# Encoder layer: three-branch attention, gated mixing, and convolutional GELU feed-forward

A Trainium2 kernel in raw Bass, and a series of changes to it. Each change is traced through the code, then its result is given.

SP streams weight tiles into a four-slot ring `raw`; the Scalar engine copies each tile to `whi` and Pool subtracts to get the remainder `wlo` (for tiles `B_UP` and `B_UP + 1` both go to `pages` instead), and PE forms each weight product from three float32r matmuls (`triple`). Attention runs over 48 slots, 12 units times 4 query tiles: `qk` makes scores, Vector and Scalar do the softmax, PE turns the probabilities, and `pv` multiplies them with the values. Queries, keys, probabilities and results live in high and low pages of the shared SBUF tensor `pages`, which later phases reuse for mixing and feed-forward. Every engine has its own instruction stream, and counting semaphores such as `w_hi_done`, `w_lo_done`, `tile_used`, `pv_done` and `q_lo_cleared` order them. Gated mixing, the output projection and the feed-forward follow through the same ring.

## The inputs

The reference program's inputs, by name, type and shape:

~~~text
x: float32 [1, 512, 1024]
w_in: float32 [1, 1024, 3840]
lambda_q1: float32 [1, 64]
lambda_k1: float32 [1, 64]
lambda_q2: float32 [1, 64]
lambda_k2: float32 [1, 64]
subln_g: float32 [1, 128]
t5_table: float32 [32, 12]
sinks: float32 [1, 8]
c_rel_table: float32 [1, 320, 8]
w_proj_a: float32 [1, 512, 1024]
w_proj_b: float32 [1, 512, 1024]
w_proj_c: float32 [1, 512, 1024]
w_gate: float32 [1, 1024, 3072]
b_gate: float32 [1, 3072]
w_out: float32 [1, 1024, 1024]
g_pre_mix: float32 [1, 1024]
g_post_mix: float32 [1, 1024]
g_pre_ffn: float32 [1, 1024]
g_post_ffn: float32 [1, 1024]
w_ffn_up: float32 [1, 1024, 5632]
conv_w: float32 [1, 3, 5632]
conv_b: float32 [1, 5632]
w_ffn_down: float32 [1, 2816, 1024]
~~~

## The kernel

This version passes the check below. Parts that the changes do not touch are left out, as marked.

~~~python
import concourse.bass as bass
from concourse import mybir
from contextlib import ExitStack
ALU = mybir.AluOpType
ACT = mybir.ActivationFunctionType
F32 = mybir.dt.float32
F32R = mybir.dt.float32r
P = 128
SEQ, D = 512, 1024
CHUNK = 64
KT = D // P
TT = SEQ // P
FF = 2816
FT = FF // P
A_HEADS, PAIR_HEADS = 4, 8
UNITS = 12
SLOTS = UNITS * TT
RING = 4
SLOT_CUTS = {"A": (0, 5, 11, 17, 24), "C": (0, 5, 10, 16, 24), "B": (0, 6, 11, 17, 24)}
WARM_UP = (28, 16)
EPS, SUB_EPS = 1e-6, 1e-5
LAM_INIT = 0.2
NEG = -1e30
LOWEST = -3.0e38
BIAS_LEN = SEQ - 1 + CHUNK
REL0 = SEQ - 1
DIAG = SEQ - P
QA, KA, VA, QB, KB, VB, QC, KC, VC = 0, 512, 1024, 1536, 2048, 2176, 2304, 2816, 3328
Y_HI, Y_LO = 0, UNITS
QK_PG, V_PG, PT_PG, K_LAST_PG = 24, 34, 38, 42
Q_LO_PG = Y_HI + 10
MIX_HI, MIX_LO = 24, 32
ACT_HI, ACT_LO = 0, FT
EARLY_PG = 16
N_PAGES = 2 * FT
SC_BANK, PT_BANK, O_BANK, G_BANK = 0, 2, 4, 6
P_PAGE, YTOK_PAGE, BIAS_PAGE = 0, 2, 4
T_ATT = 3 * 9 + 3 * 3 + 2
T_MIX = 4 * KT
T_OUT = KT
T_UP = 2 * FT
T_DOWN = FT
B_MIX = T_ATT
B_OUT = B_MIX + T_MIX
B_UP = B_OUT + T_OUT
B_DOWN = B_UP + T_UP
T_ALL = B_DOWN + T_DOWN
def branch(u):
    return "A" if u < 4 else "C" if u < 8 else "B"
def t5_runs(last):
    def bucket(rel):
        n = abs(rel)
        if n < 8:
            b = n
        else:
            b = 8
            while b < 15 and n * n >= 64 * 2 ** (b - 7):
                b += 1
        return b + (16 if rel > 0 else 0)
    runs = []
    for rel in range(-REL0, last + 1):
        if runs and runs[-1][2] == bucket(rel):
            runs[-1][1] = rel
# ... lines 64 to 88 left out
TILES, STEPS, FINISH = attention_gemms()
QK_TILES = [t for t, (kind, _) in enumerate(TILES) if kind in "qk"]
def split_slot(t):
    return -1 if t < RING else FINISH[t - RING] + 1
def keys_of(u, qt):
    if branch(u) != "B":
        return 0, [(kt, 0, P) for kt in range(qt + 1)]
    if qt == 0:
        return 0, [(0, 0, P)]
    return qt * P - CHUNK, [(qt, 0, P), (qt - 1, CHUNK, CHUNK)]
def bias_index(u, m):
    return u if u < 4 else 4 + 2 * (u - 4) + m
def build_encoder(nc, x, w_in, lambda_q1, lambda_k1, lambda_q2, lambda_k2, subln_g, t5_table, sinks,
# ... lines 102 to 112 left out
    bias_dram = nc.dram_tensor("bias_by_distance", [heads_all, BIAS_LEN], F32, kind="Internal")
    with ExitStack() as ctx:
        def sb(name, shape, dtype=F32):
            return ctx.enter_context(nc.sbuf_tensor(name, shape, dtype))
        def sem(name):
            return ctx.enter_context(nc.semaphore(name))
        raw = sb("ring_raw", [P, RING, 1024])
        whi = sb("ring_hi", [P, RING, 1024], F32R)
        wlo = sb("ring_lo", [P, RING, 1024], F32R)
        u_hi = sb("u_hi", [P, KT, SEQ], F32R)
        u_lo = sb("u_lo", [P, KT, SEQ], F32R)
# ... lines 124 to 153 left out
        psum = ctx.enter_context(nc.psum_tensor("banks", [P, 8, 512], F32))
# ... lines 155 to 165 left out
        bgate_in = wide[0:24, 1, 128:256]
        k8 = [t[:].rearrange("p r (k n) -> p r k n", n=P) for t in (raw, whi, wlo)]
        raw_k, whi_k, wlo_k = k8
        def bank2(t):
            return psum[:, 2 * t:2 * t + 2, :].rearrange("p h n -> p (h n)")
        def turned_tokens(t, done):
            return bank2(TT - 1 - t if done == 0 else t).rearrange("p (k n) -> p k n", n=P)
        def junk(n, t):
            i = 2 * (2 * t + n - 1 if n in (1, 2) else t)
            return pages[:, i:i + 2, :].rearrange("p h n -> p (h n)")
        def split_tile(t):
            if B_UP <= t < B_UP + 2:
                i = EARLY_PG + 4 * (t - B_UP)
                return [pages[:, j:j + 2, :].rearrange("p h n -> p (h n)") for j in (i, i + 2)]
            return whi[:, t % RING, :], wlo[:, t % RING, :]
        def turned_rows(b):
            return psum[:, b, :].rearrange("p (t n) -> p t n", n=P)[:, :, ::-1]
        def tiled(page):
            return page.rearrange("p (t n) -> p t n", n=P)
        def v_page(u, part):
            return V_PG + 2 * ((u if u < 8 else 8) % 2) + part
        def q_page(u, m):
            return QK_PG + 5 * (u % 2) + m
        def q_lo_page(u, m):
            return QK_PG + 5 * (u % 2) + 2 if m == 0 else Q_LO_PG + u % 2
        def k_page(u, m):
            return QK_PG + 5 * (u % 2) + 3 + m
        def k_shared_page(group, part):
            return (QK_PG + 2, K_LAST_PG)[group] + part
        def proj_bank(g):
            return O_BANK + 1 if g == 2 else G_BANK + g % 2
        def half_rows(m):
            return slice(CHUNK * m, CHUNK * (m + 1))
        x_loaded = [sem(f"x_loaded{t}") for t in range(TT)]
        small_loaded = [sem(f"small_loaded{i}") for i in range(9)]
# ... lines 201 to 207 left out
        w_hi_done = sem("w_hi_done")
        w_lo_done = sem("w_lo_done")
        tile_used = sem("tile_used")
        ident_zero = sem("ident_zero")
        ident_done = sem("ident_done")
        mask_done = sem("mask_done")
        mask_b_done = sem("mask_b_done")
        q_lo_cleared = sem("q_lo_cleared")
        probs_cleared = sem("probs_cleared")
        squares = sem("squares")
        mean_done = sem("mean_done")
# ... lines 219 to 270 left out
        def norm_count(n, t):
            return (t + 1, 4 + 2 * t + 1, 4 + 2 * t + 2, 12 + t + 1)[n]
        def y_count(u, half):
            return u + 1 if u < 4 else 4 + 2 * (u - 4) + half + 1
        def y_parts(u, half):
            out = []
            for m in range(2):
                src = m if branch(u) == "C" else (u - 8) // 2
                bank = psum[CHUNK * src:CHUNK * (src + 1), O_BANK + half, :].rearrange("p (t m n) -> p t m n", t=2, m=2)
                out.append((bank[:, :, m, ::-1], slice(CHUNK * m, CHUNK * (m + 1)),
                            slice(2 * P * half, 2 * P * (half + 1))))
            return out
        @block.sync
        def _(sp):
            def load_x(t):
                sp.dma_start(x_tok[:, t, :], x_rows[t]).then_inc(x_loaded[t], 16)
# ... lines 287 to 289 left out
            def load_small():
                sp.dma_start(t5_in, t5_table).then_inc(small_loaded[0], 16)
                sp.dma_start(crel_in, c_rel_table[0].rearrange("(a p) h -> p a h", p=64)).then_inc(small_loaded[1], 16)
                sp.dma_start(conv_in[:, 0:3, :], conv_w[0].rearrange("c (j n) -> j c n", n=P)).then_inc(small_loaded[3], 16)
                sp.dma_start(conv_in[:, 3, :], conv_b[0].rearrange("(j n) -> j n", n=P)).then_inc(small_loaded[4], 16)
                sp.dma_start(bgate_in, b_gate[0].rearrange("(j n) -> j n", n=P)).then_inc(small_loaded[5], 16)
                for i, v in enumerate((lambda_q1, lambda_k1, lambda_q2, lambda_k2)):
                    sp.dma_start(lam_in[:, i, :], v[0].partition_broadcast(P)).then_inc(small_loaded[7], 16)
                sp.dma_start(sink[:], sinks[0].partition_broadcast(P)).then_inc(small_loaded[6], 16)
                sp.dma_start(sub_raw[:], subln_g[0].rearrange("(n a) -> n a", a=1)).then_inc(small_loaded[8], 16)
            def load(t, r, dst, src):
                sp.dma_start(dst[0], src[0]).then_inc(raw_loaded[r], 16)
                sp.dma_start(dst[1], src[1]).then_inc(raw_loaded[r], 16)
            def ring_free(t):
                sp.wait_ge(w_hi_done, t - RING + 1)
                sp.wait_ge(w_lo_done, t - RING + 1)
            def by_k(t, r, src, n=KT):
                h = n // 2
                load(t, r, (raw_k[:, r, 0:h, :], raw_k[:, r, h:n, :]), (src[:, 0:h, :], src[:, h:n, :]))
            def by_row(t, r, src):
                load(t, r, (raw[:, r, 0:512], raw[:, r, 512:1024]), (src[:, 0:512], src[:, 512:1024]))
            def load_bias(b, head):
                pg = BIAS_PAGE + b % 4
                j0 = DIAG - CHUNK if head >= 4 and head < 12 else 0
                j1 = DIAG if j0 else 0
                base = head * BIAS_LEN + REL0 - DIAG - (P - 1)
                sp.dma_start(scratch[0:CHUNK, pg, j1:SEQ],
                              bass.AP(bias_dram, base + j1, [[1, CHUNK], [1, SEQ - j1]]))\
                   .then_inc(bias_loaded[b % 4], 16)
                sp.dma_start(scratch[CHUNK:P, pg, j0:DIAG + CHUNK],
                              bass.AP(bias_dram, base + CHUNK + j0, [[1, CHUNK], [1, DIAG + CHUNK - j0]]))\
                   .then_inc(bias_loaded[b % 4], 16)
            def head_of(u, m):
                return u if u < 4 else 12 + 2 * (u - 4) + m if u < 8 else 4 + 2 * (u - 8) + m
            first = {"A": (QA, KA, VA, 0), "C": (QC, KC, VC, 4), "B": (QB, KB, VB, 8)}
            def load_biases(u):
                sp.wait_ge(biased, 2 * TT * (u - 1))
                for m in range(2):
                    load_bias(bias_index(u, m), head_of(u, m))
            bias_before = {}
            for u in range(4, UNITS - 1):
                bias_before[min(t for t in range(2 * RING, T_ATT) if split_slot(t - RING) >= TT * (u - 1))] = u
            for t, (kind, n) in enumerate(TILES):
                if t == 2 * RING:
# ... lines 334 to 358 left out
                        r = (B_MIX + 4 * j + c) % RING
                        m = i * 2 + j
                        ring_free(t)
                        if c < 2:
                            by_k(t, r, gate_v[:, :, m + 8 * (c + 1), :])
                        elif c == 2:
                            load(t, r, (raw_k[:, r, 0:4, :], raw_k[:, r, 4:8, :]),
                                 (proj_v[0][:, :, m, :], proj_v[2][:, :, m, :]))
                        else:
                            by_k(t, r, proj_v[1][:, :, m, :], 4)
            for k in range(KT):
                ring_free(B_OUT + k)
                by_row(B_OUT + k, (B_OUT + k) % RING, wout_v[:, k, :])
            with sp.Fori(0, FT // 2, 1) as i:
                for j in range(2):
                    for c in range(2):
                        t = i * 4 + (B_UP + 2 * j + c)
                        ring_free(t)
                        by_k(t, (B_UP + 2 * j + c) % RING, up_v[:, :, i * 2 + (j + FT * c), :])
            for k in range(2):
                ring_free(B_DOWN + k)
                by_row(B_DOWN + k, (B_DOWN + k) % RING, down_v[:, k, :])
            with sp.Fori(0, (FT - 2) // 4, 1) as i:
                for j in range(4):
                    t = i * 4 + (B_DOWN + 2 + j)
                    ring_free(t)
                    by_row(t, (B_DOWN + 2 + j) % RING, down_v[:, i * 4 + (2 + j), :])
            for t in range(TT - 1):
                sp.wait_ge(h_done, TT + t + 1)
                sp.dma_start(out_rows[t], x_tok[:, t, :]).then_inc(stored, 16)
            for h in range(2):
                sp.wait_ge(h_done, 2 * TT + h)
                c = slice(h * D // 2, (h + 1) * D // 2)
                sp.dma_start(out_rows[TT - 1][:, c], x_tok[:, TT - 1, c]).then_inc(stored, 16)
            sp.wait_ge(stored, 16 * (TT + 1))
        @block.gpsimd
        def _(pool):
            pool.memset(ident[:], 0.0).then_inc(ident_zero, 1)
            pool.memset(minus_half[:], -0.5).then_inc(ident_zero, 1)
            pool.wait_ge(ident_zero, 1)
            pool.affine_select(out=ident[:], in_=ident[:], compare_op=ALU.not_equal, fill=1.0, base=0,
                               pattern=[[-1, P]], channel_multiplier=1).then_inc(ident_done, 1)
            pool.wait_ge(ident_zero, 2)
            def w_lo(t, r):
                pool.wait_ge(w_hi_done, t + 1)
                pool.tensor_tensor(wlo[:, r, :], raw[:, r, :], whi[:, r, :].bitcast(F32),
                                   ALU.subtract).then_inc(w_lo_done, 1)
            def w_lo_early(t):
                pool.wait_ge(w_hi_done, t + 1)
                hi, lo = split_tile(t)
                pool.tensor_tensor(lo, raw[:, t % RING, :], hi.bitcast(F32), ALU.subtract).then_inc(w_lo_done, 1)
            def rstd(n, t):
                c = norm_count(n, t)
                pool.wait_ge(squares, c)
                pool.tensor_scalar(norm_ms[:, n, t:t + 1], norm_ss[:, n, t:t + 1], 1.0 / D, EPS,
                                   ALU.mult, ALU.add).then_inc(mean_done, 1)
                pool.wait_ge(mean_done, c)
                pool.tensor_tensor(norm_rstd[:, n, t:t + 1], norm_ms[:, n, t:t + 1], minus_half[:, 0:1],
                                   ALU.pow).then_inc(rstd_done, 1)
            def head_norm(u):
                pool.wait_ge(head_sq, TT * (u + 1))
                pool.tensor_scalar(head_ms[:, u % 2, :], head_ss[:, u % 2, :], 1.0 / P, SUB_EPS,
                                   ALU.mult, ALU.add).then_inc(head_mean, 1)
                pool.wait_ge(head_mean, u + 1)
                pool.tensor_tensor(head_rstd[:, u % 2, :], head_ms[:, u % 2, :], minus_half[:],
                                   ALU.pow).then_inc(head_rstd_done, 1)
            rstd(0, 0)
            rstd(0, 1)
            w_lo(0, 0)
            rstd(0, 2)
            rstd(0, 3)
            for t in range(1, RING):
                w_lo(t, t)
            pool.wait_ge(w_lo_done, RING)
            pool.wait_ge(xs_turned, TT)
            pool.memset(scratch[CHUNK:P, BIAS_PAGE:BIAS_PAGE + 4, DIAG + CHUNK:SEQ], NEG).then_inc(mask_done, 1)
            pool.wait_ge(mask_done, 1)
            for s in range(SLOTS):
                u, qt = divmod(s, TT)
                for t in range(T_ATT + RING):
                    if split_slot(t) == s and t >= RING:
                        w_lo(t, t % RING)
                if qt == 1 and 1 <= u <= 4:
                    head_norm(u - 1)
                if s == TT * 8 + 1:
                    pool.wait_ge(pv_done, TT * 8)
                    pool.wait_ge(w_lo_done, sum(split_slot(t) <= s for t in range(T_ATT + RING)))
                    pool.memset(pages[0:CHUNK, PT_PG:PT_PG + 4, P:2 * P].bitcast(F32), 0.0).then_inc(probs_cleared, 1)
                    pool.wait_ge(probs_cleared, 1)
                if s in (TT * 7, TT * 8):
                    h = s // TT - 7
                    pool.wait_ge(biased, 2 * s)
                    pool.wait_ge(w_lo_done, sum(split_slot(t) <= s for t in range(T_ATT + RING)))
                    pool.memset(scratch[0:CHUNK, BIAS_PAGE + 2 * h:BIAS_PAGE + 2 * h + 2, DIAG - CHUNK:DIAG], NEG)\
                        .then_inc(mask_b_done, 1)
                    pool.wait_ge(mask_b_done, h + 1)
            for t in range(RING):
                if split_slot(T_ATT + t) == SLOTS:
                    w_lo(T_ATT + t, (T_ATT + t) % RING)
            with pool.Fori(0, (B_UP - B_MIX - RING) // 4, 1) as i:
                for j in range(4):
                    w_lo(i * 4 + (B_MIX + RING + j), (B_MIX + RING + j) % RING)
            for t in range(TT):
                if t == 0:
                    w_lo_early(B_UP)
                rstd(1, t)
                if t == 0:
                    w_lo_early(B_UP + 1)
                if t == TT - 1:
                    w_lo(B_UP + 2, (B_UP + 2) % RING)
                rstd(2, t)
            w_lo(B_UP + 3, (B_UP + 3) % RING)
            rest = T_ALL - B_UP - RING
            with pool.Fori(0, rest // 4, 1) as i:
                for j in range(4):
                    w_lo(i * 4 + (B_UP + RING + j), (B_UP + RING + j) % RING)
            for t in range(T_ALL - rest % 4, T_ALL):
                w_lo(t, t % RING)
            for t in range(TT - 1):
                rstd(3, t)
            t, c = TT - 1, norm_count(3, TT - 1)
            ms = norm_ms[:, 3, t:t + 1]
            pool.wait_ge(squares, c)
            pool.tensor_scalar(ms, norm_ss[:, 3, t:t + 1], 1.0 / D, EPS, ALU.mult, ALU.add).then_inc(mean_done, 1)
            pool.wait_ge(squares, c + 1)
            pool.wait_ge(mean_done, c)
            pool.tensor_scalar(last_ss[:], last_ss[:], 1.0 / D, ms, ALU.mult, ALU.add).then_inc(mean_done, 1)
            pool.wait_ge(mean_done, c + 1)
            pool.tensor_tensor(norm_rstd[:, 3, t:t + 1], last_ss[:], minus_half[:, 0:1], ALU.pow)\
                .then_inc(rstd_done, 1)
        @block.scalar
        def _(act):
            def w_hi(t, r, n):
                act.wait_ge(raw_loaded[r], 32 * (n + 1))
                act.copy(whi[:, r, :], raw[:, r, :]).then_inc(w_hi_done, 1)
            def w_hi_at(t):
                if t >= RING:
                    act.wait_ge(tile_used, t - RING + 1)
                w_hi(t, t % RING, t // RING)
            def square(n, t, src, width=D):
                act.activation(junk(n, t)[:, 0:width], src, ACT.Square, accum_out=norm_ss[:, n, t:t + 1]).then_inc(squares, 1)
            def u_high(t, done):
                act.wait_ge(xs_turned, done + t + 1)
                act.copy(u_hi[:, :, t * P:(t + 1) * P], turned_tokens(t, done)).then_inc(u_hi_done, 1)
# ... lines 503 to 573 left out
            def y_high_a(u):
                act.wait_ge(y_turned, u + 1)
                act.wait_ge(lam_done, 3)
                act.activation(tiled(pages[:, Y_HI + u, :]), turned_rows(PT_BANK), ACT.Copy,
                               scale=sub_col[:]).then_inc(y_hi, 1)
            def y_high(s):
                u, qt = divmod(s, TT)
                act.wait_ge(pv_done, s + 1)
                for src, rows, to in y_parts(u, qt // 2):
                    last = act.copy(pages[rows, Y_HI + u, to].rearrange("p (t n) -> p t n", t=2), src)
                last.then_inc(y_hi, 1)
            for s in range(SLOTS):
# ... lines 586 to 588 left out
                act.wait_ge(negmax_done, s + 1)
                n = P * (qt + 1) if branch(u) != "B" else P + CHUNK * (qt > 0)
                for m in range(2):
                    sp_m = scratch[:, P_PAGE + m, 0:n]
# ... lines 593 to 597 left out
                if qt == 2 and 1 <= u <= 4:
                    y_high_a(u - 1)
                split_now = [t for t in range(RING, T_ATT + RING) if split_slot(t) == s]
                for t in split_now[:1]:
                    w_hi_at(t)
# ... lines 603 to 609 left out
                if s > 4 * TT and qt % 2 == 0:
                    y_high(s - 1)
                for g in range(3, T_ATT):
                    if FINISH[g] == s:
                        proj_out(g)
            probs_high(SLOTS - 1)
            y_high(SLOTS - 1)
            for t in range(RING):
                if split_slot(T_ATT + t) == SLOTS:
                    w_hi_at(T_ATT + t)
            def mix_unit(m, i, j):
                first = B_MIX + 4 * j
# ... lines 622 to 636 left out
            def ds(v):
                return slice(v, v + 1) if isinstance(v, int) else bass.ds(v, 1)
            act.wait_ge(biased, 2 * SLOTS)
            act.wait_ge(probs_turned, SLOTS)
# ... lines 641 to 652 left out
            for t in range(B_UP, B_UP + 2):
                act.wait_ge(raw_loaded[t % RING], 32 * (t // RING + 1))
                act.copy(split_tile(t)[0], raw[:, t % RING, :]).then_inc(w_hi_done, 1)
            def sq_out(t):
                if t < TT - 1:
                    act.wait_ge(wout_done, t + 1)
                else:
                    act.wait_ge(tile_used, B_OUT + KT)
                square(1, t, bank2(t))
            def sq_h(t):
                act.wait_ge(h_done, t + 1)
                square(2, t, x_tok[:, t, :])
# ... lines 665 to 685 left out
                        act.wait_ge(act_lo, f - 1)
                    act.activation(wide[:, 4 + 2 * j + c, :], psum[:, 2 * j + c, :], ACT.Identity,
                                   scale=cols[:, 88:132][:, ds(f + FT * c)],
                                   bias=cols[:, 132:176][:, ds(f + FT * c)]).then_inc(taps, 1)
                    w_hi(t, (first + c) % RING, n + 1)
                act.wait_ge(conv, f * 5 + 2)
                act.activation(wide[:, 4 + 2 * j, :], wide[:, 4 + 2 * j, :], ACT.Gelu_apprx_tanh).then_inc(gelu_done, 1)
                act.wait_ge(conv, f * 5 + 5)
                act.copy(pages[:, f + ACT_HI, :], wide[:, 4 + 2 * j, :]).then_inc(act_hi, 1)
            for j in range(2):
                ffn_unit(j, None, j)
            with act.Fori(1, FT // 2, 1) as i:
                for j in range(2):
                    ffn_unit(i * 2 + j, i, j)
            act.dma_start(g_post, g_post_ffn[0].partition_broadcast(P)).then_inc(gain_ffn_loaded, 16)
            for t in range(B_DOWN + RING, B_DOWN + RING + 2):
                w_hi_at(t)
            with act.Fori(0, (T_DOWN - RING - 2) // 4, 1) as i:
                for j in range(4):
                    b = B_DOWN + RING + 2 + j
                    act.wait_ge(tile_used, i * 4 + (b - RING + 1))
                    w_hi(None, b % RING, i + b // RING)
            for t in range(TT - 1):
                act.wait_ge(down_done, t + 1)
                square(3, t, bank2(t))
            act.wait_ge(down_done, TT)
            square(3, TT - 1, psum[:, 2 * TT - 2, :], 512)
            act.wait_ge(tile_used, T_ALL)
            act.activation(junk(3, TT - 1)[:, 512:1024], psum[:, 2 * TT - 1, :], ACT.Square, accum_out=last_ss[:])\
               .then_inc(squares, 1)
        @block.vector
        def _(dve):
            sub = ALU.subtract
            def xs(n, t, dst):
                dve.wait_ge(rstd_done, norm_count(n, t))
                dve.scalar_tensor_tensor(out=dst, in0=x_tok[:, t, :], scalar=norm_rstd[:, n, t:t + 1],
                                         in1=g_pre, op0=ALU.mult, op1=ALU.mult).then_inc(xs_done, 1)
            def u_low(t, done):
                dve.wait_ge(u_hi_done, done + t + 1)
                cols_t = slice(t * P, (t + 1) * P)
                dve.tensor_tensor(u_lo[:, :, cols_t], turned_tokens(t, done),
                                  u_hi[:, :, cols_t].bitcast(F32), sub).then_inc(u_lo_done, 1)
            dve.memset(pages[CHUNK:P, QK_PG + 2:QK_PG + 8:5, :].bitcast(F32), 0.0).then_inc(q_lo_cleared, 1)
            dve.memset(pages[0:CHUNK, Q_LO_PG:Q_LO_PG + 2, :].bitcast(F32), 0.0).then_inc(q_lo_cleared, 1)
            dve.wait_ge(small_loaded[2], 16)
            for h in range(2):
                for t in (2 * h, 2 * h + 1):
                    xs(0, t, x_tok[:, t, :])
                for t in (2 * h, 2 * h + 1):
                    u_low(t, 0)
            def tables():
                dve.wait_ge(tables_turned, 1)
                dve.tensor_copy(tab_ab[:], psum[0:12, O_BANK, 0:32]).then_inc(tables_out, 1)
                dve.tensor_copy(cols[:], psum[:, O_BANK, 32:232]).then_inc(tables_out, 1)
                dve.tensor_copy(dist_c[:, REL0 - 256:BIAS_LEN], psum[0:8, O_BANK + 1, 0:BIAS_LEN - REL0 + 256])\
                   .then_inc(tables_out, 1)
                dve.wait_ge(small_loaded[7], 64)
                for i in range(2):
                    dve.tensor_tensor_reduce(lam_in[:, 2 * i, :], lam_in[:, 2 * i, :], lam_in[:, 2 * i + 1, :], 1.0, 0.0,
                                             ALU.mult, ALU.add, lam_dot[:, i:i + 1]).then_inc(lam_dots, 1)
                dve.wait_ge(tables_out, 3)
                for lo, hi, b in t5_runs(CHUNK - 1):
                    last = dve.tensor_copy(dist_ab[:, REL0 + lo:REL0 + hi + 1],
                                           tab_ab[:, b:b + 1].to_broadcast([12, hi - lo + 1]))
                last.then_inc(dist_done, 1)
                dve.tensor_copy(dist_c[:, 0:REL0 - 256],
                                dist_c[:, REL0 - 256:REL0 - 255].to_broadcast([8, REL0 - 256])).then_inc(dist_done, 1)
                dve.wait_ge(lam_exps, 1)
                dve.tensor_tensor(lam_dif[:], lam_exp[:, 1:2], lam_exp[:, 0:1], sub).then_inc(lam_done, 1)
                dve.wait_ge(lam_done, 1)
                dve.tensor_scalar(neg_lam[:], lam_dif[:], -LAM_INIT, None, ALU.add).then_inc(lam_done, 1)
                dve.wait_ge(small_loaded[8], 16)
                dve.tensor_scalar(sub_col[:], sub_raw[:], 1.0 - LAM_INIT, None, ALU.mult).then_inc(lam_done, 1)
                dve.wait_ge(small_loaded[6], 16)
                dve.wait_ge(lam_done, 3)
                dve.wait_ge(mask_done, 1)
            def proj_low(g):
                kind, n = TILES[g]
                src = psum[:, proj_bank(g), :]
                if kind not in "qk":
                    return
                dve.wait_ge(proj_act, g + 1)
                if kind == "q":
                    for m in range(2):
                        if n < 8:
                            hi, lo = pages[half_rows(m), q_page(n, m), :], pages[half_rows(m), q_lo_page(n, m), :]
# ... lines 772 to 789 left out
            def probs_low(s):
# ... lines 791 to 798 left out
                else:
                    for b, (_, p0, nk) in enumerate(blocks):
                        c = slice(b * P, (b + 1) * P)
                        last = dve.tensor_tensor(pages[p0:p0 + nk, PT_PG + 2:PT_PG + 4, c],
                                                 psum[0:nk, PT_BANK:PT_BANK + 2, c],
                                                 pages[p0:p0 + nk, PT_PG:PT_PG + 2, c].bitcast(F32), sub)
                    last.then_inc(probs_lo, 1)
            def y_low_a(u):
                dve.wait_ge(y_hi, u + 1)
                hi, lo = tiled(pages[:, Y_HI + u, :].bitcast(F32)), tiled(pages[:, Y_LO + u, :])
                dve.scalar_tensor_tensor(out=lo, in0=turned_rows(PT_BANK), scalar=sub_col[:],
                                         in1=hi, op0=ALU.mult, op1=sub).then_inc(y_lo, 1)
            def y_low(s):
                u, qt = divmod(s, TT)
                dve.wait_ge(y_hi, y_count(u, qt // 2))
                for src, rows, to in y_parts(u, qt // 2):
                    hi, lo = (pages[rows, page + u, to].rearrange("p (t n) -> p t n", t=2) for page in (Y_HI, Y_LO))
                    last = dve.tensor_tensor(lo, src, hi.bitcast(F32), sub)
                last.then_inc(y_lo, 1)
# ... lines 818 to 832 left out
            def softmax_in(s):
                u, qt = divmod(s, TT)
                k0, blocks = keys_of(u, qt)
                n = sum(b[2] for b in blocks)
                j0 = k0 - qt * P + DIAG
                if s >= 1:
# ... lines 839 to 857 left out
            def softmax_out(s):
# ... lines 859 to 876 left out
                else:
                    n = sum(b[2] for b in keys_of(u, qt)[1])
                    for m in range(2):
                        p_m = scratch[:, P_PAGE + m, 0:n]
                        last = dve.tensor_scalar(p_m, p_m, recip[:, s % 2, m:m + 1], None, ALU.mult)
                    last.then_inc(probs_ready, 1)
            def results(s):
# ... lines 884 to 888 left out
                if qt == 1 and 1 <= u <= 4:
                    yt = scratch[:, YTOK_PAGE + (u - 1) % 2, :].rearrange("p (t n) -> p t n", n=P)
                    dve.wait_ge(head_rstd_done, u)
                    dve.tensor_tensor(yt, yt, head_rstd[:, (u - 1) % 2, :].unsqueeze(2).to_broadcast([P, TT, P]),
                                      ALU.mult).then_inc(head_normed, 1)
                for g in range(3, T_ATT):
                    if FINISH[g] == s and not projection_low_at_once(g):
                        proj_low(g)
            def projection_low_at_once(g):
                return TILES[g][0] == "q" and TILES[g][1] <= 8
            for s in range(SLOTS):
# ... lines 900 to 909 left out
                if qt == 2 and 1 <= u <= 4:
                    y_low_a(u - 1)
                for g in range(3, T_ATT):
                    if FINISH[g] == s and projection_low_at_once(g):
                        proj_low(g)
# ... lines 915 to 921 left out
                def used(c):
                    return first + c + 1 if i is None else i * 8 + (first + c + 1)
# ... lines 924 to 943 left out
            def scale(n, t, dst):
                dve.wait_ge(squares, norm_count(n, t))
                dve.tensor_tensor(dst, bank2(t), g_post, ALU.mult).then_inc(scaled, 1)
            def residual(n, t, src, count, parts=1):
                dve.wait_ge(scaled, count)
                dve.wait_ge(rstd_done, norm_count(n, t))
                for i in range(parts):
                    c = slice(i * D // parts, (i + 1) * D // parts)
                    dve.scalar_tensor_tensor(out=x_tok[:, t, c], in0=src[:, c], scalar=norm_rstd[:, n, t:t + 1],
                                             in1=x_tok[:, t, c], op0=ALU.mult, op1=ALU.add).then_inc(h_done, 1)
            def xs_ffn(t):
                if 1 <= t < TT - 1:
                    dve.wait_ge(xs_turned, TT + t)
                xs(2, t, xs_ffn_page[t])
            def scale_out(t):
                if t >= 1:
                    dve.wait_ge(h_done, t)
                scale(1, t, tmp)
# ... lines 962 to 1002 left out
            for t in range(TT):
# ... lines 1004 to 1007 left out
                else:
                    for h in range(2):
                        dve.wait_ge(squares, norm_count(3, t) + h)
                        half = slice(512 * h, 512 * (h + 1))
                        dve.tensor_tensor(page[:, half], psum[:, 2 * t + h, :], g_post[:, half], ALU.mult)\
                           .then_inc(scaled, 1)
                    residual(3, t, page, TT + t + 2, 2)
        @block.tensor
        def _(pe):
            def triple(out, lhs_hi, lhs_lo, rhs_hi, rhs_lo, start, stop):
                pe.matmul(out, lhs_hi, rhs_hi, start=start, stop=False)
                pe.matmul(out, lhs_hi, rhs_lo, start=False, stop=False)
                return pe.matmul(out, lhs_lo, rhs_hi, start=False, stop=stop)
            def turn_tables():
                for i in (0, 1, 3, 4, 5):
                    pe.wait_ge(small_loaded[i], 16)
                pe.transpose(psum[0:12, O_BANK, 0:32], t5_in, ident[0:32, 0:32])
                for c in range(4):
                    pe.transpose(psum[:, O_BANK, 32 + 44 * c:76 + 44 * c], conv_in[:, c, :], ident[0:44, 0:44])
                pe.transpose(psum[:, O_BANK, 208:232], bgate_in, ident[0:24, 0:24])
                for a in range(5):
                    last = pe.transpose(psum[0:8, O_BANK + 1, 64 * a:64 * a + 64], crel_in[:, a, :], ident[0:64, 0:64])
                last.then_inc(tables_turned, 1)
            def turn_tokens(t, done, src):
                pe.wait_ge(xs_done, done + t + 1)
                for k in range(KT):
                    last = pe.transpose(turned_tokens(t, done)[:, k, :], src[:, k * P:(k + 1) * P], ident[:])
                last.then_inc(xs_turned, 1)
            pe.wait_ge(ident_done, 1)
            def keep_clock_up(turns):
                for _ in range(turns):
                    pe.transpose(psum[:, 0, 0:P], ident[:], ident[:])
# ... lines 1040 to 1043 left out
            def bank_free(g):
                if g == 2:
                    pe.wait_ge(tables_out, 3)
                else:
                    kind = TILES[g - 2][0]
                    pe.wait_ge(proj_act, g - 1)
                    if kind in "qk":
                        pe.wait_ge(proj_lo, QK_TILES.index(g - 2) + 1)
            def gemm_steps(steps):
                for g, k in steps:
                    r = g % RING
                    if k == 0:
                        pe.wait_ge(w_lo_done, g + 1)
                        bank_free(g)
                    mm = triple(psum[:, proj_bank(g), :], whi_k[:, r, k, :], wlo_k[:, r, k, :],
                                u_hi[:, k, :], u_lo[:, k, :], k == 0, k == KT - 1)
                    if k == KT - 1:
                        mm.then_inc(tile_used, 1)
            def qk(s):
                u, qt = divmod(s, TT)
                k0, blocks = keys_of(u, qt)
                n = sum(b[2] for b in blocks)
                if qt == 0:
                    g = max(g for g in QK_TILES if TILES[g] in (("q", u), ("k", u)))
# ... lines 1068 to 1070 left out
                for m in range(2):
                    cq, ck = slice(qt * P, (qt + 1) * P), slice(k0, k0 + n)
                    if branch(u) != "B":
                        pairs = [(pages[:, pg, cq], pages[:, k_page(u, m), ck])
# ... lines 1075 to 1081 left out
            def turn_v(u):
                pe.wait_ge(proj_act, [g for g, x in enumerate(TILES) if x == ("v", u)][0] + 1)
                if u >= 1:
                    pe.wait_ge(probs_lo, 4 * u)
                for t in range(TT):
                    last = pe.transpose(psum[:, PT_BANK, t * P:(t + 1) * P], v_feat[:, t * P:(t + 1) * P], ident[:])
                last.then_inc(v_turned, 1)
            def turn_y(u, s):
                pe.wait_ge(probs_lo, s)
                pe.wait_ge(head_normed, u + 1)
                for t in range(TT):
                    last = pe.transpose(psum[:, PT_BANK, t * P:(t + 1) * P],
                                        scratch[:, YTOK_PAGE + u % 2, t * P:(t + 1) * P], ident[:])
                last.then_inc(y_turned, 1)
            def pv(s):
# ... lines 1097 to 1109 left out
                if s == 4 * 8 + 1:
                    pe.wait_ge(probs_cleared, 1)
                for b, (kt, _, _) in enumerate(blocks):
                    pc = slice(b * P, (b + 1) * P)
                    v_hi_b, v_lo_b = (pages[:, pg, kt * P:(kt + 1) * P] for pg in (vh, vl))
                    if branch(u) == "A":
# ... lines 1116 to 1142 left out
            for h in range(2):
                pe.wait_ge(u_lo_done, 2 * h + 2)
                half = slice(2 * P * h, 2 * P * (h + 1))
                for g in range(2):
                    pe.wait_ge(w_lo_done, g + 1)
                    for k in range(KT):
                        mm = triple(psum[:, proj_bank(g), half], whi_k[:, g, k, :], wlo_k[:, g, k, :],
# ... lines 1150 to 1158 left out
            def gate_product(first, c, bank):
                for k in range(KT):
                    mm = triple(psum[:, bank + c, :], whi_k[:, (first + c) % RING, k, :],
                                wlo_k[:, (first + c) % RING, k, :], u_hi[:, k, :], u_lo[:, k, :],
                                k == 0, k == KT - 1)
                mm.then_inc(tile_used, 1)
            pe.wait_ge(q_lo_cleared, 2)
            qk(0)
            for s in range(SLOTS):
# ... lines 1168 to 1178 left out
            pe.wait_ge(biased, 2 * SLOTS)
            pe.wait_ge(w_lo_done, B_MIX + 1)
            gate_product(B_MIX, 0, 0)
            turn_probs(SLOTS - 1)
            pe.wait_ge(w_lo_done, B_MIX + 2)
            gate_product(B_MIX, 1, 0)
            pv(SLOTS - 1)
            def mix_unit(m, i, j):
                first = B_MIX + 4 * j
                bank = 4 * j
                if i is None:
                    if j == 1:
                        pe.wait_ge(y_lo, y_count(UNITS - 1, 1))
                        pe.wait_ge(proj_act, T_ATT)
                else:
                    pe.wait_ge(gated, m * 5 - 5)
                def w_ready(c):
                    pe.wait_ge(w_lo_done, first + c + 1 if i is None else i * 8 + (first + c + 1))
                for c in range(2):
                    if i is not None or j == 1:
# ... lines 1199 to 1219 left out
            def out_step(k, t, half):
                r = (B_OUT + k) % RING
                cols_t = slice(t * P, (t + 1) * P)
                return triple(psum[:, 2 * t + half, :], pages[:, MIX_HI + k, cols_t], pages[:, MIX_LO + k, cols_t],
                              whi[:, r, 512 * half:512 * half + 512], wlo[:, r, 512 * half:512 * half + 512],
                              k == 0, k == KT - 1)
            for k in range(RING):
                pe.wait_ge(w_lo_done, B_OUT + k + 1)
                for t in range(TT):
                    if k == 0 and t == 0:
# ... lines 1230 to 1237 left out
            for t in range(TT):
                for k in range(RING, KT):
                    pe.wait_ge(w_lo_done, B_OUT + k + 1)
                    for half in range(2):
                        mm = out_step(k, t, half)
# ... lines 1243 to 1248 left out
            def ffn_unit(f, i, j):
# ... lines 1250 to 1252 left out
                for c in range(2):
                    r = (first + c) % RING
                    pe.wait_ge(w_lo_done, first + c + 1 if i is None else i * 4 + (first + c + 1))
                    for k in range(KT):
                        mm = triple(psum[:, 2 * j + c, :], whi_k[:, r, k, :], wlo_k[:, r, k, :],
                                    u_hi[:, k, :], u_lo[:, k, :], k == 0, k == KT - 1)
                    mm.then_inc(tile_used, 1)
            def up_half(c, h):
                pe.wait_ge(w_lo_done, B_UP + c + 1)
                half = slice(2 * P * h, 2 * P * (h + 1))
                w_hi_t, w_lo_t = (w.rearrange("p (k n) -> p k n", n=P) for w in split_tile(B_UP + c))
                for k in range(KT):
                    mm = triple(psum[:, c, half], w_hi_t[:, k, :], w_lo_t[:, k, :],
                                u_hi[:, k, half], u_lo[:, k, half], k == 0, k == KT - 1)
                if h == 1:
                    mm.then_inc(tile_used, 1)
# ... lines 1269 to 1279 left out
            def down_step(k, t, half):
                r = (B_DOWN + k) % RING
                cols_t = slice(t * P, (t + 1) * P)
                return triple(psum[:, 2 * t + half, :], pages[:, ACT_HI + k, cols_t], pages[:, ACT_LO + k, cols_t],
                              whi[:, r, 512 * half:512 * half + 512], wlo[:, r, 512 * half:512 * half + 512],
                              k == 0, k == FT - 1)
            for k in range(FT - RING):
                pe.wait_ge(w_lo_done, B_DOWN + k + 1)
                pe.wait_ge(act_lo, k + 1)
                for t in (2, 3, 0, 1):
# ... lines 1290 to 1295 left out
            for t in range(TT - 1):
                for k in range(FT - RING, FT):
                    pe.wait_ge(w_lo_done, B_DOWN + k + 1)
                    for half in range(2):
                        mm = down_step(k, t, half)
# ... lines 1301 to 1308 left out
_INS = ['x', 'w_in', 'lambda_q1', 'lambda_k1', 'lambda_q2', 'lambda_k2', 'subln_g', 't5_table', 'sinks',
        'c_rel_table', 'w_proj_a', 'w_proj_b', 'w_proj_c', 'w_gate', 'b_gate', 'w_out', 'g_pre_mix',
        'g_post_mix', 'g_pre_ffn', 'g_post_ffn', 'w_ffn_up', 'conv_w', 'conv_b', 'w_ffn_down']
_OUTS = [((1, 512, 1024), 'float32')]
def kernel(**inputs):
# ... lines 1314 to 1319 left out
    for name in _INS:
        a = _np.ascontiguousarray(inputs[name])
        arrays[f"in_{name}_dram"] = a
        args.append(nc.dram_tensor(f"in_{name}_dram", a.shape, _mybir.dt.from_np(a.dtype), kind="ExternalInput").ap())
    for i, (shape, dtype) in enumerate(_OUTS):
        dt = _mybir.dt.from_np(_np.dtype(dtype))
        args.append(nc.dram_tensor(f"out_{i}_dram", shape, dt, kind="ExternalOutput").ap())
# ... lines 1327 to 1331 left out
~~~

## The check

Each version is built for the chip and then run in the instruction-level simulator with its race detector on. The run must end, and the outputs must be finite and agree with the reference within bounds. A version can fail by a data race (a PSUM bank conflict among them), a semaphore race, a deadlock, NaN or inf, wrong values, a read of memory that it has not written, or a refusal by the build. The simulator fills memory that was never written with NaN and refuses most reads of bytes that still belong to an earlier tile.

## Change 1, to the kernel above

~~~diff
--- before.py
+++ after.py
@@ -442,9 +442,7 @@
                     head_norm(u - 1)
                 if s == TT * 8 + 1:
                     pool.wait_ge(pv_done, TT * 8)
-                    pool.wait_ge(w_lo_done, sum(split_slot(t) <= s for t in range(T_ATT + RING)))
                     pool.memset(pages[0:CHUNK, PT_PG:PT_PG + 4, P:2 * P].bitcast(F32), 0.0).then_inc(probs_cleared, 1)
-                    pool.wait_ge(probs_cleared, 1)
                 if s in (TT * 7, TT * 8):
                     h = s // TT - 7
                     pool.wait_ge(biased, 2 * s)
~~~

This change removes Pool's wait on `w_lo_done` before the memset of `pages` at `PT_PG` and its wait on `probs_cleared` after it. Two things are to be checked: whether `pool.wait_ge(pv_done, TT * 8)` alone orders that memset after every earlier access to the bytes it clears, and whether every later access to those bytes is ordered after the memset without Pool's own wait on `probs_cleared`.

The memset runs at slot 33 and clears rows 0–63, columns 128–255, of pages 38–41. `y_high(s)` waits for `pv_done` at `s + 1`, one count per slot, so 32 means that `pv` has finished slots 0–31. Slot 32 may still run, but `keys_of(8, 0)` gives one block, columns 0–127. Slot 33's second block has `p0` 64, rows 64–127. Neither writes the cleared bytes, and slot 32 does not read them. The deleted `w_lo_done` wait counted Pool's own subtracts into `wlo`, another tensor. They start at partition 0 like the memset, so each core keeps to its own sixteen partitions.

The zeros are first read in `pv(33)`, where `if s == 4 * 8 + 1:` guards `pe.wait_ge(probs_cleared, 1)`; all later PE work follows that wait. Later slots write rows 64–127 of these columns, or columns 0–127. The pages return under `MIX_LO` and `ACT_LO`, filled from products that PE issues after `pv(33)`. The deleted `probs_cleared` wait held only Pool, whose following `w_lo` calls touch `raw`, `whi` and `wlo`. Both places hold.

Verdict: it passes the check.

Result: the version passed the check.

## Change 2, to the kernel above

~~~diff
--- before.py
+++ after.py
@@ -18,6 +18,7 @@
 RING = 4
 SLOT_CUTS = {"A": (0, 5, 11, 17, 24), "C": (0, 5, 10, 16, 24), "B": (0, 6, 11, 17, 24)}
 WARM_UP = (28, 16)
+LO_PIECES = 4
 EPS, SUB_EPS = 1e-6, 1e-5
 LAM_INIT = 0.2
 NEG = -1e30
@@ -401,8 +402,10 @@
             pool.wait_ge(ident_zero, 2)
             def w_lo(t, r):
                 pool.wait_ge(w_hi_done, t + 1)
-                pool.tensor_tensor(wlo[:, r, :], raw[:, r, :], whi[:, r, :].bitcast(F32),
-                                   ALU.subtract).then_inc(w_lo_done, 1)
+                for i in range(LO_PIECES):
+                    c = slice(1024 // LO_PIECES * i, 1024 // LO_PIECES * (i + 1))
+                    last = pool.tensor_tensor(wlo[:, r, c], raw[:, r, c], whi[:, r, c].bitcast(F32), ALU.subtract)
+                last.then_inc(w_lo_done, 1)
             def w_lo_early(t):
                 pool.wait_ge(w_hi_done, t + 1)
                 hi, lo = split_tile(t)
~~~

This change makes `w_lo` compute its row of `wlo` in `LO_PIECES` column slices, one Pool subtract each, with `w_lo_done` incremented by the last subtract alone. Two things are to be checked: whether the slices together cover all 1024 columns of the row, and whether the increment of `w_lo_done` by `last` means that the earlier pieces too have finished reading `raw` and `whi` and writing `wlo`.

With `LO_PIECES` 4, `1024 // LO_PIECES` is 256, and `c` runs over 0–255, 256–511, 512–767 and 768–1023. The same `c` indexes `wlo`, `raw` and `whi`, so the four subtracts cover the row once, without gap or overlap. `pool.wait_ge(w_hi_done, t + 1)` still precedes all four, and for a reused slot in attention `w_hi_at` first waits for `tile_used` at `t - RING + 1`, so even the first piece overwrites `wlo` only after PE has used the old tile. The change leaves the later phases' waits ahead of `w_hi` as they were, and the first piece starts no earlier than the whole subtract did.

Each subtract covers partitions 0–127, so core k handles the same sixteen partitions in every piece. The Trainium skill's GPSIMD Engine Reference says that a core begins an instruction after finishing its share of the one before, and that an instruction completes only when all eight cores have. Completion of `last` therefore includes every core's shares of pieces one to three.

`w_lo_done` still rises by one per tile. `pe.wait_ge(w_lo_done, g + 1)`, `ring_free` and `pool.wait_ge(w_lo_done, RING)` ahead of the `scratch` memset keep their counts and their meaning.

Verdict: it passes the check.

Result: the version passed the check.

## Change 3, to the kernel above

~~~diff
--- before.py
+++ after.py
@@ -725,8 +725,6 @@
                 cols_t = slice(t * P, (t + 1) * P)
                 dve.tensor_tensor(u_lo[:, :, cols_t], turned_tokens(t, done),
                                   u_hi[:, :, cols_t].bitcast(F32), sub).then_inc(u_lo_done, 1)
-            dve.memset(pages[CHUNK:P, QK_PG + 2:QK_PG + 8:5, :].bitcast(F32), 0.0).then_inc(q_lo_cleared, 1)
-            dve.memset(pages[0:CHUNK, Q_LO_PG:Q_LO_PG + 2, :].bitcast(F32), 0.0).then_inc(q_lo_cleared, 1)
             dve.wait_ge(small_loaded[2], 16)
             for h in range(2):
                 for t in (2 * h, 2 * h + 1):
~~~

This change deletes the Vector engine's two memsets that zero parts of `pages` at `QK_PG + 2` and `Q_LO_PG`, along with their increments of `q_lo_cleared`. Two things are to be checked: whether `pe.wait_ge(q_lo_cleared, 2)` is still reached by increments elsewhere in the kernel, and whether the half rows of `pages` that those memsets covered are written before `qk` reads them.

PE executes `pe.wait_ge(q_lo_cleared, 2)` directly before `qk(0)`. The two deleted memsets gave one increment each, exactly the 2 asked for. In the printed code the semaphore is now only created and waited for, so its count stays 0 and PE stops there.

`q_lo_page` gives page 26 or 31 for `m` 0 and page 10 or 11 for `m` 1. `proj_low` writes `half_rows(m)`: rows 0–63 of the first pair, rows 64–127 of the second. The opposite halves belonged to the memsets, and `qk` takes whole query pages through `pages[:, pg, cq]`, so they would be read without having been written. This second fault is never reached, because PE stops before the read.

Without the scores of slot 0 there is no row maximum, so the Scalar engine stays at `act.wait_ge(negmax_done, s + 1)`. Tiles from `RING` on are split after that line, so `w_hi_done` stays at 4. Pool's `w_lo(4, 0)` needs 5, and SP's `ring_free(8)` needs 8 - 4 + 1 = 5. Every engine is parked behind PE: deadlock.

Verdict: it deadlocks.

Result: the version deadlocked.

~~~text
DeadlockException: Deadlock detected!
simulate(): machine quiescent with 21 timeline(s) still parked — deadlock:
  core 0 I-103: parked on SemWait { wait: SyncWait { sync_type: semaphore, id: 126, ant_name: Some("w_hi_done"), wait_mode: sem_ge_imm, wait_value: Some(5), wait_reg: None }, receive_overhead_ns: 0 }
  core 0 I-2035: parked on SemWait { wait: SyncWait { sync_type: semaphore, id: 150, ant_name: Some("scores"), wait_mode: sem_ge_imm, wait_value: Some(1), wait_reg: None }, receive_overhead_ns: 11 }
  core 0 I-3647: parked on SemWait { wait: SyncWait { sync_type: semaphore, id: 133, ant_name: Some("q_lo_cleared"), wait_mode: sem_ge_imm, wait_value: Some(2), wait_reg: None }, receive_overhead_ns: 12 }
[cut]
~~~
